# A change to a kernel

A Trainium2 kernel in raw Bass. Each change is traced through the code before it is run; then its result is given, and at the end why.

## The inputs

From the reference program:

~~~python
D_MODEL = 1024
BATCH = 1
SEQ = 512
DEPTH = 2
N_MIXERS = 4
D_FF = 2816
NORM_EPS = 1e-6
N_SUBLAYERS = 3
N_ADA = 3 * N_SUBLAYERS
POOL_WINDOWS = (2, 4, 8, 16)
POOL_GROUP = D_MODEL // len(POOL_WINDOWS)
POOL_MAX_W = max(POOL_WINDOWS)
FOX_HEADS = 16
FOX_HEAD_DIM = D_MODEL // FOX_HEADS
FOX_BLOCK = 128
S5_GROUP = 16
S5_GROUPS = D_MODEL // S5_GROUP
S5_STATE = 64
S5_DT_MIN = 1e-3
S5_DT_MAX = 1e-1
CONV_WIDTH = 3
LAYERS_PER_MIXER = tuple(len(range(m, DEPTH, N_MIXERS)) for m in range(N_MIXERS))
HEAD_DIM = 64
A_HEADS = 8
B_HEADS = 4
DILATED_CONFIGS = ((128, 1), (512, 4), (2048, 16))
MAX_WINDOW = 2048
Q_BLOCK = 128
A_WIDTH = A_HEADS * HEAD_DIM
B_QK_WIDTH = B_HEADS * 2 * HEAD_DIM
B_V_WIDTH = B_HEADS * 2 * HEAD_DIM
ATTN_IN = 3 * A_WIDTH + 2 * B_QK_WIDTH + B_V_WIDTH
ATTN_OUT = A_WIDTH + B_V_WIDTH
ATTN_SPLITS = (A_WIDTH, 2 * A_WIDTH, 3 * A_WIDTH, 3 * A_WIDTH + B_QK_WIDTH, 3 * A_WIDTH + 2 * B_QK_WIDTH)
LRU_WIDTH = D_MODEL
LRU_BLOCKS = 8
def setup_inputs(seed=0):
    out = dict(first_inputs(seed))
    for name, value in second_inputs(seed + 1).items():
        if name != "x":
            out[name + "_2"] = value
    return out
def setup_inputs(seed=0):
    import zlib
    import numpy as np
    out = dict(_drawn_inputs(seed))
    spreads = {}
    factors = {'norm_g': 3.893,
     'pool_scale': 3.228,
     'fox_q_gain': 8.0,
     'fox_k_gain': 8.0,
     'attn_norm_2': 3.626,
     'a_q_norm_2': 32.708,
     'a_k_norm_2': 40.372,
     'b_q_norm_2': 7.292,
     'b_k_norm_2': 7.352,
     'b_sub_norm_2': 157.857,
     'b_lam_q1_2': 32.448,
     'b_lam_k1_2': 200.0,
     'rec_norm_2': 20.439,
     'rec_conv_b_2': 13.783,
     'rec_gate_a_b_2': 58.646,
     'rec_gate_x_b_2': 57.278,
     'ffn_norm_2': 18.45,
     'ffn_conv_b_2': 31.924}
    for name, (base, spread) in spreads.items():
        noise = np.random.default_rng([zlib.crc32(name.encode()), seed]).standard_normal(out[name].shape)
        drawn = base * np.exp(spread * noise) if base else spread * noise
        out[name] = __import__('jax').numpy.asarray(drawn.astype(out[name].dtype))
    for name, factor in factors.items():
        out[name] = (out[name] * factor).astype(out[name].dtype)
    return out
~~~

## The kernel

This version passes the check below. Parts that the changes do not touch are left out, as marked.

~~~python
from contextlib import ExitStack, nullcontext
import numpy as np
import concourse.bass as bass
from concourse import mybir
F32, F32R, BF16, I32 = mybir.dt.float32, mybir.dt.float32r, mybir.dt.bfloat16, mybir.dt.int32
ALU = mybir.AluOpType
ACT = mybir.ActivationFunctionType
S, D, KT = 512, 1024, 8
DFF, FFN2 = 2816, 3072
NSUB = 6
ADA = 3 * D
EPS = 1e-6
RING = 4
HEADS, HD = 16, 64
MASKED = -1e30
RSQRT_SEED = float(0x5F3759DF)
SEG = [0, 128, 384, 768, 1280]
# ... lines 18 to 24 stand in the diff
T_COMBINED = ((4, True), (7, True), (6, False))
T_AHEAD = {True: ((2, True), (3, False), (0, False), (1, True), (2, False)), False: ((2, True), (3, True), (0, False))}
TURN_BANK = 5
SECOND = (4, 5, 6, 7, 0, 1, 2, 3)
COMBINED = 4
SUM_SLOT = 3
HALF = S // 2
STAT = 256
FULL_TILES = {"start": 4, "ffn": 2, "poolmix": 0, "project": 1}
BAND = 144
NBAND = 4 * 2 * BAND
NADA = 24
ADA_RING = 3
LOG1P = [1 / 3, 1 / 5, 1 / 7, 1 / 9, 1 / 11, 1 / 13, 1 / 15]
_COLS = [("adab", NSUB * 24), ("ng", NSUB * KT), ("cond", KT), ("pscale", KT), ("attn_norm", KT), ("rec_norm", KT),
         ("ffn_norm", 2 * KT), ("fq", 1), ("fk", 1), ("aq", 1), ("ak", 1), ("bq", 1), ("bk", 1), ("bsub", 1),
         ("bf", 1), ("ffnconv", 2 * 12 * 4 * 4), ("recconv", KT * 5), ("gbias", KT * 2), ("aparam", KT),
         ("lam", 256)]
COL, NCOL = {}, 0
for _n, _w in _COLS:
    COL[_n] = NCOL
    NCOL += _w
ADA_ORDER = [(0, j) for j in range(16, NADA)] + [(s, j) for s in range(1, NSUB) for j in range(NADA)]
ADA_BY = {0: 8 + 2 * NADA, 2: 8 + 4 * NADA, 3: 8 + 5 * NADA}
def tail_signals(nt, full):
    order = [(t, None) for t in range(full)] + [(t, h) for h in range(2) for t in range(full, 4)]
    at, n = {}, 0
    for t, h in order:
        by_chunk = h != 0 and (t + 1) * nt % 8 == 0
        n += not by_chunk
        at[t, h] = by_chunk, (t + 1) * nt // 8 if by_chunk else n
    return order, at, n
def cols(h):
    return slice(0, S) if h is None else slice(HALF * h, HALF * h + HALF)
def x_parts(nm):
    full = 4 + nm["full"]
    return [(k, None) for k in range(full)] + [(k, h) for h in range(2) for k in range(full, KT)]
def h_parts(nm):
    m = nm["m"]
    return [(k, h) for h in range(2) for k in range(m)] + [(k, None) for k in range(m, KT)]
def make_plan(upto=None):
    seq = [("start", {})]
    for s in range(NSUB):
        seq.append(("norm", dict(s=s)))
        if s == 1:
            seq.append(("poolmix", dict(s=s)))
        elif s == 4:
# ... lines 72 to 86 left out
    for i, (kind, f) in enumerate(seq):
# ... lines 88 to 99 left out
        elif kind == "ffn":
# ... lines 101 to 110 left out
        elif kind == "poolmix":
            add.update(c=2, g=4, x=10)
        elif kind == "attproj":
            add.update(c=24 + f["fox"], g=6, q=4)
        elif kind == "attend":
            add.update(g=1, a=HEADS, o=KT - 1)
        elif kind == "project":
            add.update(c=8, g=2, x=9, td=tail_signals(8 - f["ahead"], full)[2])
        elif kind == "rec":
            add.update(c=8 + 2 + 8, g=2 + 4 + 2, o=KT)
        elif kind == "finish":
# ... lines 122 to 124 left out
    for st, after in zip(plan, plan[1:] + [None]):
# ... lines 126 to 129 left out
def build(nc, A, out, upto=None):
    plan, NCH = make_plan(upto)
    ctx = ExitStack()
    with ctx:
# ... lines 134 to 182 left out
        QB = arena[:, 0:4096].rearrange("p (k t) -> p k t", k=KT)
        KB = arena[:, 4096:8192].rearrange("p (k t) -> p k t", k=KT)
        VB = arena[:, 8192:12288].rearrange("p (k c) -> p k c", k=4)
        XIN = QB.rearrange("p k t -> p (k t)").rearrange("p (a c) -> p a c", a=4)
        ROOT0 = WK[:, 3, :]
        SH0 = HT[:, 1, :]
        ADA0 = arena[:, 4096:12288].rearrange("p (a c) -> p a c", a=8)
        condb = acc[:, 1, 0:1024]
        ada_tiles = [acc[:, 1, 1024:2048], acc[:, 1, 2048:3072], piece[:, 0:1024]]
        accf = acc[:, :, :].rearrange("p a c -> p (a c)")
        SP_ = accf[:, 0:5120].rearrange("p (s c) -> p s c", s=4)
        OT = accf[:, 5120:6144].rearrange("p (s q w) -> p s q w", s=2, q=4)
        OT_flat = lambda pair: OT[:, pair % 2, :, :].rearrange("p q w -> p (q w)")
        TB = [TBb[:, :], piece[:, 0:1280], TBa[:, 0, :], TBa[:, 1, :]]
        SQ_JUNK = piece[:, 1280:1536].bitcast(BF16).rearrange("p (q w) -> p q w", q=4)
        ZT = arena[:, 0:4096].rearrange("p (a c) -> p a c", a=4)
        acc_tiles = acc[:, :, :].rearrange("p a c -> p (a c)").rearrange("p (k t) -> p k t", k=12)
        spare_tiles = piece[:, :].rearrange("p (k t) -> p k t", k=3)
        def lru_r(t):
            o = (4096 if t < 4 else 10240) + 512 * (t % 4)
            return arena[:, o:o + 512]
        def lru_i(t):
            return acc_tiles[:, t, :]
        def lru_t(t):
            if t >= 6:
                return bands[:, 512 * (t % 2):512 * (t % 2) + 512]
            return (SG, PR, HT)[t // 2][:, t % 2, :]
        def lru_a(t):
            return arena[:, 512 * (t - 2):512 * (t - 2) + 512] if 2 <= t < 6 else spare_tiles[:, t % 2, :]
        XOUT = acc_tiles[:, 0:8, :].rearrange("p k t -> p (k t)").rearrange("p (a c) -> p a c", a=4)
        lru_x = spare_tiles[:, 2, :]
        def gelu_at(i):
            return acc_tiles[:, 8:12, :] if i == 0 else WK[:, :, :]
        PS = [ctx.enter_context(nc.psum_tensor(f"PS{i}", [128, 4, 512], F32)) for i in range(2)]
        def plain(fox, i):
            return fox or i >= COMBINED
        def tile_of(fox, i):
            return i if fox else SECOND[i]
        def before(pair, a, b):
            n = min(max(pair - PAIRS, 0), COMBINED)
            return a * (pair - n) + b * n
        def t_rounds(fox, i):
            if i == 0:
                return T_AHEAD[fox]
            return T_FIRST if fox else T_PLAIN if plain(fox, i) else T_COMBINED
# ... lines 228 to 234 stand in the diff
        raw_full = [sem(f"raw_full{r}") for r in range(RING)]
        ada0_in = [sem(f"ada0_in{i}") for i in range(8)]
        ada_in = [sem(f"ada_in{i}") for i in range(ADA_RING)]
        bias_in = [sem(f"bias_in{i}") for i in range(4)]
        hi_done, lo_done, chunk_used, bank_free = (sem(n) for n in (
            "hi_done", "lo_done", "chunk_used", "bank_free"))
        ident_in, cond_in, mods_in, rest_in, bands_in = (sem(n) for n in (
            "ident_in", "cond_in", "mods_in", "rest_in", "bands_in"))
        x_in = [sem(f"x_in{i}") for i in range(2)]
        ones_done, identb_done, bonesr_done, first_squares, x_copied, root_kept = (sem(n) for n in (
            "ones_done", "identb_done", "bonesr_done", "first_squares", "x_copied", "root_kept"))
        x_copied_vec, x_copied_late = (sem(n) for n in ("x_copied_vec", "x_copied_late"))
        cond_act, cond_wide, cond_done, ada0_step, ada_step = (sem(n) for n in (
            "cond_act", "cond_wide", "cond_done", "ada0_step", "ada_step"))
        xt_done, x_ready, sq_ready, sq_added, sq_used, mean_ready = (sem(n) for n in (
            "xt_done", "x_ready", "sq_ready", "sq_added", "sq_used", "mean_ready"))
        tile_done = sem("tile_done")
        seed_ready, root_ready, rb_ready = (sem(n) for n in (
            "seed_ready", "root_ready", "rb_ready"))
        ht_done, hh_done, h_ready, vec_step, act_step = (sem(n) for n in (
            "ht_done", "hh_done", "h_ready", "vec_step", "act_step"))
        gate_act, act_hi, a_ready, conv_base, tap_done, prod = (sem(n) for n in (
            "gate_act", "act_hi", "a_ready", "conv_base", "tap_done", "prod"))
        qk_square, qk_stat, qk_var, qk_root, qk_done, v_half = (sem(n) for n in (
            "qk_square", "qk_stat", "qk_var", "qk_root", "qk_done", "v_half"))
        qk_hi, qk_lo, f_read, f_wide = (sem(n) for n in ("qk_hi", "qk_lo", "f_read", "f_wide"))
        f_neg, f_exp, f_log, cum_done, cum_out = (sem(n) for n in (
            "f_neg", "f_exp", "f_log", "cum_done", "cum_out"))
        score_done, s_ready, p_ready, tr_done, pt_act, pt_vec = (sem(n) for n in (
            "score_done", "s_ready", "p_ready", "tr_done", "pt_act", "pt_vec"))
        pv_done, pv_read, sub_normed, o_turned, o_kept, o_hi, o_ready = (sem(n) for n in (
            "pv_done", "pv_read", "sub_normed", "o_turned", "o_kept", "o_hi", "o_ready"))
        bias_masked, rz_ready, combined, sub_summed, rz_spread, rz_copied = (sem(n) for n in (
            "bias_masked", "rz_ready", "combined", "sub_summed", "rz_spread", "rz_copied"))
        pool_step, sub_root = (sem(n) for n in ("pool_step", "sub_root"))
        lam_dot, lam_exp, sp_neg, sp_exp = (sem(n) for n in (
            "lam_dot", "lam_exp", "sp_neg", "sp_exp"))
        mixed, mixed_all, pooled = (sem(n) for n in ("mixed", "mixed_all", "pooled"))
        rc_base, rc_tap, rc_conv, rc_hi, rc_ready = (sem(n) for n in (
            "rc_base", "rc_tap", "rc_conv", "rc_hi", "rc_ready"))
        gate_used, gates_done, tanh_done, exp_done, t_read, root_done = (sem(n) for n in (
            "gate_used", "gates_done", "tanh_done", "exp_done", "t_read", "root_done"))
        ix_late = sem("ix_late")
        ix_done, y_done, gelu_ready, y_prod, y_hi = (sem(n) for n in (
# ... lines 279 to 292 left out
        def o_tile(fox, i):
            return OW[:, tile_of(fox, i), :]
# ... lines 295 to 302 left out
        def _(sp):
# ... lines 304 to 310 left out
            def load(c, slot):
                sp.dma_start(raw[:, slot, :], A["stream"][c, :, :]).then_inc(raw_full[slot], 16)
# ... lines 313 to 352 left out
        def _(pl):
# ... lines 354 to 364 left out
            for st in plan:
                if st["kind"] == "attend":
                    if st["fox"]:
                        pl.wait_ge(rest_in, 48)
                        pl.wait_ge(cum_done, 1)
                        for qt in range(4):
                            pl.dma_start(negcum[:, SEG[qt]:SEG[qt + 1]], HT[0:HEADS, 0, 0:128 * (qt + 1)]).then_inc(cum_out, 16)
                        pl.wait_ge(cum_out, 64)
                    for i in range(PAIRS):
# ... lines 374 to 378 left out
                        for u in range(2):
                            h, slot = 2 * tile_of(st["fox"], i) + u, 2 * (pair % 2) + u
                            if st["fox"]:
                                pl.dma_start(TB[slot], negcum[h:h + 1, :].broadcast_to((128, SEG[4]))).then_inc(bias_in[slot], 16)
                            else:
                                table = h if h < 8 else 8 + (h - 8) // 2
                                pl.dma_start(TB[slot], A["alibi"][table, :, :]).then_inc(bias_in[slot], 16)
                        for u in range(2) if st["fox"] else ():
                            slot = 2 * (pair % 2) + u
                            pl.wait_ge(bias_in[slot], 16 * (i // 2 + 1))
                            for qt in range(4):
                                diagonal = TB[slot][:, SEG[qt + 1] - 128:SEG[qt + 1]]
# ... lines 391 to 417 left out
        def _(act):
# ... lines 419 to 452 left out
            def square(nm, k, h=None):
# ... lines 454 to 460 left out
                slot = (i - 1) % 3 if i >= 1 and k else SUM_SLOT
                F(WK[:, slot, cols(h)], X[:, k, cols(h)], ACT.Square).then_inc(sq_ready, 1)
# ... lines 463 to 506 left out
            def pair_exp(pair, i, rounds):
                n = 0
                for rnd, qts in enumerate(ROUNDS):
                    for u in range(2):
                        for qt in qts:
# ... lines 512 to 514 left out
                            slot = 2 * (pair % 2) + u
# ... lines 516 to 518 left out
                            seg = SP_[:, slot, SEG[qt]:SEG[qt + 1]]
                            F(seg, seg, ACT.Exp, bias=NM[:, slot, qt:qt + 1], scale=-1.0,
                              accum_out=Z[:, slot, qt:qt + 1]).then_inc(p_ready, 1)
            def keep_turned(i, g):
                act.wait_ge(o_turned, i + 1)
                F(o_tile(False, i), attend_bank(TURN_BANK, g), ACT.Copy, scale=gains[:, 6:7]).then_inc(o_kept, 1)
            def o_high(p0, n, fox):
                if plain(fox, n):
                    act.wait_ge(pv_read, p0 + n + 1)
                else:
                    act.wait_ge(o_kept, n + 1)
                F(HH[:, tile_of(fox, n), :], o_tile(fox, n), ACT.Copy).then_inc(o_hi, 1)
            def turned_copies(pair, i, fox, g):
# ... lines 532 to 534 left out
                for r, (bank, mine) in enumerate(t_rounds(fox, i)):
                    n = min(4, 10 * (1 + plain(fox, i)) - m)
                    if mine:
                        act.wait_ge(tr_done, before(pair, 5, 3) + r + 1)
                        F(PTS[:, m:m + n, :], attend_bank(bank, g)[:, 0:128 * n], ACT.Copy).then_inc(pt_act, 1)
                    m += n
            def hidden_group(st, e, g, c_end, cv, j, dt, it):
# ... lines 542 to 544 left out
                else:
                    for t in range(4):
                        col = COL["ffnconv"] + ((st["conv"] * 12 + j) * 4 + t) * 4
                        if isinstance(it, int):
                            w2, b = par[:, col + 2:col + 3], par[:, col + 3:col + 4]
                        else:
                            w2 = par[:, bass.ds(it * 32 + (col + 2), 1)]
                            b = par[:, bass.ds(it * 32 + (col + 3), 1)]
# ... lines 553 to 561 left out
            for st in plan:
# ... lines 563 to 594 left out
                elif kind == "ffn":
# ... lines 596 to 631 left out
                elif kind == "poolmix":
# ... lines 633 to 641 left out
                elif kind == "project":
# ... lines 643 to 645 left out
                elif kind == "attproj":
# ... lines 647 to 695 left out
                elif kind == "attend":
                    p0, fox = st["a"] // 2, st["fox"]
                    for i in range(2, PAIRS + 2):
                        if i < PAIRS:
                            pair_exp(p0 + i, i, (0,))
                        if plain(fox, i - 2):
                            act.wait_ge(rz_spread, before(p0 + i - 1, 1, 0))
                            if i >= 4:
                                act.wait_ge(pv_read, p0 + i - 3)
                            if not fox:
                                act.wait_ge(o_turned, min(i - 3, COMBINED))
                            F(OT_flat(p0 + i - 2), attend_bank(spread_bank(i - 2), g), ACT.Copy).then_inc(rz_copied, 1)
                        if i == 4 and not fox:
                            keep_turned(0, g)
                        if i < PAIRS:
                            pair_exp(p0 + i, i, (1,))
                        if i == PAIRS:
                            o_high(p0, 0, fox)
                            o_high(p0, 1, fox)
                        if i <= PAIRS:
                            turned_copies(p0 + i - 1, i - 1, fox, g)
                        if i < PAIRS:
                            pair_exp(p0 + i, i, (2,))
                        if not plain(fox, i - 2):
                            b = p0 + i - 2
                            act.wait_ge(pv_read, b + 1)
# ... lines 722 to 725 left out
                            for qt in range(4):
                                F(SQ_JUNK[:, qt, :], OT[:, b % 2, qt, :], ACT.Square, accum_out=SZ[:, b % 2, qt:qt + 1])\
# ... lines 728 to 732 left out
                elif kind == "rec":
                    c0, g0 = c, g
                    def rec_base(t):
                        col = COL["recconv"] + t * 5
                        F(WK[:, t % 4, :], PS[(g0 + t // 4) % 2][:, t % 4, :], ACT.Identity, bias=par[:, col + 4:col + 5],
                          scale=par[:, col + 3:col + 4]).then_inc(rc_base, 1)
# ... lines 739 to 827 left out
                elif kind == "finish":
# ... lines 829 to 831 left out
                elif kind == "start":
# ... lines 833 to 842 left out
        def _(dve):
            at = dict(split=0, step=0, ada=0)
            TT, TS, STT = nc.vector.tensor_tensor, nc.vector.tensor_scalar, nc.vector.scalar_tensor_tensor
# ... lines 846 to 849 left out
            def split(c, dc=0):
                r = c % RING
                dve.wait_ge(hi_done, dc + (c + 1))
                TT(wl[:, r, :], raw[:, r, :], wh[:, r, :].bitcast(F32), ALU.subtract).then_inc(lo_done, 1)
# ... lines 854 to 857 left out
            def rsqrt(y, v, t, last=None):
                link(TS(y.bitcast(I32), v.bitcast(I32), -0.5, RSQRT_SEED, ALU.mult, ALU.add))
                for i in range(3):
                    link(TT(t, v, y, ALU.mult))
# ... lines 862 to 867 left out
            def log1p_half(w, e, z, p):
                link(TS(z, e, 2.0, None, ALU.add))
                link(nc.vector.reciprocal(z, z))
                link(TT(w, e, z, ALU.mult))
                link(TT(z, w, w, ALU.mult))
# ... lines 873 to 878 left out
            def late_constants():
# ... lines 880 to 882 left out
                TT(sp4[:, 0, :], sp4[:, 0, :], P("aparam", 0, KT), ALU.min).then_inc(sp_neg, 1)
# ... lines 884 to 896 left out
                link(TT(lam[:, 4:5], lam[:, 3:4], lam[:, 2:3], ALU.subtract))
                link(TS(lam[:, 5:6], lam[:, 4:5], -0.2, None, ALU.add))
            def add_out(st, g, c_end, first, gate):
                dve.wait_ge(chunk_used, c_end)
                for t in range(4):
                    k = first + t
                    x, p = X[:, k, :], PS[g % 2][:, t, :]
                    if gate is None:
                        ins = TT(x, p, x, ALU.add)
# ... lines 906 to 913 left out
            def ada0_done(k):
                dve.wait_ge(ada0_step, 2 * k + 2)
                shift, scale = mod[:, 0, k:k + 1], mod[:, 0, 8 + k:9 + k]
                TT(shift, shift, P("adab", k), ALU.add)
# ... lines 918 to 923 left out
            def first_mean(nm):
                dve.wait_ge(first_squares, 8)
                link(TT(st4[:, 0, :], st4[:, 3, :], st4[:, 4, :], ALU.add))
# ... lines 927 to 947 left out
            def add_square(nm, k, h=None):
# ... lines 949 to 953 left out
                TT(total, total, WK[:, (i - 1) % 3, cols(h)], ALU.add).then_inc(sq_added, 1)
# ... lines 955 to 959 left out
            def norm_root(nm, h):
# ... lines 961 to 963 left out
                link(TT(t_, v, y, ALU.mult))
# ... lines 965 to 975 left out
            def h_lo(nm, j):
# ... lines 977 to 981 left out
                else:
                    TT(hl, ht, hh, ALU.subtract).then_inc(h_ready, 1)
            def norm_head(nm, add_x):
# ... lines 985 to 994 left out
                elif nm["full"] == 2:
# ... lines 996 to 1036 left out
            def modulation(s):
                lo = 16 if s == 0 else 0
                link(TT(mod[:, s, lo:24], mod[:, s, lo:24], P("adab", 24 * s + lo, 24 - lo), ALU.add))
# ... lines 1040 to 1044 left out
                if s == 1:
                    link(TT(gate, gate, P("pscale", 0, KT), ALU.mult))
            def tilewise_tail(st, c, g, nt, gate):
# ... lines 1048 to 1054 left out
                def add_x(k, h=None):
# ... lines 1056 to 1061 left out
                    if gate is None:
                        ins = TT(x, p, x, ALU.add)
# ... lines 1064 to 1072 left out
            def pair_scores(pair, i, fox, g, rounds):
                if 0 in rounds and i >= 2:
                    dve.wait_ge(tr_done, before(pair - 1, 5, 3))
                for rnd, qts in enumerate(ROUNDS):
                    for u in range(2) if rnd in rounds else ():
                        slot = 2 * (pair % 2) + u
                        if rnd == 0 and fox:
                            dve.wait_ge(bias_masked, 2 * pair + u + 1)
                        elif rnd == 0:
                            dve.wait_ge(bias_in[slot], 16 * (4 + i // 2 + 1))
                        dve.wait_ge(score_done, 6 * pair + 2 * rnd + u + 1)
                        for qt in qts:
                            w, o = 128 * (qt + 1), (128 if qt == 2 else 0)
                            nc.vector.tensor_tensor_reduce(
                                SP_[:, slot, SEG[qt]:SEG[qt + 1]], attend_bank(u + 2 * (rnd == 0), g)[:, o:o + w],
                                TB[slot][:, SEG[qt]:SEG[qt + 1]], -1.0, 3e38,
                                ALU.add, ALU.min, NM[:, slot, qt:qt + 1]).then_inc(s_ready, 1)
            def pair_sums(pair, i, fox):
                slot = 2 * (pair % 2)
                dve.wait_ge(p_ready, 8 * pair + 8)
                if plain(fox, i):
                    link(nc.vector.reciprocal(rz[:, slot:slot + 2, :], Z[:, slot:slot + 2, :]))
                    nc.vector.tensor_copy(rz_wide(fox, i).rearrange("p (q u f) -> p u q f", q=4, u=2),
                                          rz[:, slot:slot + 2, :].unsqueeze(3).broadcast_to((128, 2, 4, 64)))\
                        .then_inc(rz_ready, 1)
                    return
                link(nc.vector.reciprocal(rz[:, slot + 1, :], Z[:, slot + 1, :]))
                link(STT(rz[:, slot + 1, :], rz[:, slot + 1, :], lam[:, 5:6], Z[:, slot, :], ALU.mult, ALU.mult))
                for qt in (3, 2, 1, 0):
                    first, second = (SP_[:, slot + u, SEG[qt]:SEG[qt + 1]] for u in range(2))
                    STT(first, second, rz[:, slot + 1, qt:qt + 1], first, ALU.mult, ALU.add).then_inc(combined, 1)
                nc.vector.reciprocal(rz[:, slot, :], Z[:, slot, :]).then_inc(rz_ready, 1)
            def o_low(p0, n, fox):
                k = tile_of(fox, n)
                dve.wait_ge(o_hi, p0 + n + 1)
                TT(HL[:, k, :], o_tile(fox, n), HH[:, k, :].bitcast(F32), ALU.subtract)\
                    .then_inc(o_ready if n < KT - 1 else bank_free, 1)
            def turned_copies(pair, i, fox, g):
# ... lines 1111 to 1113 left out
                for r, (bank, on_act) in enumerate(t_rounds(fox, i)):
                    n = min(4, 10 * (1 + plain(fox, i)) - m)
                    if not on_act:
                        dve.wait_ge(tr_done, before(pair, 5, 3) + r + 1)
                        nc.vector.tensor_copy(PTS[:, m:m + n, :], attend_bank(bank, g)[:, 0:128 * n]).then_inc(pt_vec, 1)
                    m += n
            def hidden_group(st, e, g, cv, j, dt, it):
                dve.wait_ge(a_ready, e + 1 + it * 2)
                if st["conv"] is None:
                    dve.wait_ge(gate_act, e + 1 + it * 2)
                    TT(PR[:, :, :], SG[:, :, :], PS[g % 2][:, 2:4, :], ALU.mult).then_inc(bank_free, 1)
                else:
                    for tap in (1, 0):
                        sh = 2 - tap
                        for t in range(4):
                            col = COL["ffnconv"] + ((st["conv"] * 12 + j) * 4 + t) * 4 + tap
                            w = par[:, col:col + 1] if isinstance(it, int) else par[:, bass.ds(it * 32 + col, 1)]
# ... lines 1131 to 1135 left out
                            elif t == 3:
                                ins.then_inc(bank_free, 1)
                    dve.wait_ge(gate_act, e + 1 + it * 2)
                    TT(PR[:, :, :], SG[:, :, :], WK[:, 2:4, :], ALU.mult).then_inc(prod, 1)
# ... lines 1140 to 1142 left out
                TT(dst, PR[:, :, :], hi.bitcast(F32), ALU.subtract).then_inc(a_ready, 1)
            for st in plan:
# ... lines 1145 to 1159 left out
                elif kind == "norm":
# ... lines 1161 to 1204 left out
                elif kind == "ffn":
# ... lines 1206 to 1208 left out
                    ada = ADA_BY.get(st["gate"])
# ... lines 1210 to 1250 left out
                elif kind == "poolmix":
# ... lines 1252 to 1271 left out
                elif kind == "project":
# ... lines 1273 to 1277 left out
                elif kind == "attproj":
                    for i in range(4):
                        c += 4
                        if st["fox"] and i == 0:
# ... lines 1282 to 1290 left out
                            TT(mn, PS[(g + 1) % 2][32:32 + HEADS, 0, :], mn, ALU.add).then_inc(f_read, 1)
                            dve.wait_ge(f_read, 1)
                            link(TS(w, mn, -1.0, None, ALU.mult))
                            TT(z, w, mn, ALU.min).then_inc(f_neg, 1)
# ... lines 1295 to 1298 left out
                            link(TT(p, m, e_, ALU.subtract))
# ... lines 1300 to 1305 left out
                        for t in range(4):
                            dve.wait_ge(qk_hi, 4 * q + t + 1)
                            TT(SL[:, t, :], WK[:, t, :], SH[:, t, :].bitcast(F32), ALU.subtract).then_inc(qk_lo, 1)
                        for p in range(2):
# ... lines 1310 to 1314 left out
                            link(TT(t, SG[:, :, :], y, ALU.mult))
                            link(STT(t, t, -0.5, y, ALU.mult, ALU.mult))
                            link(STT(t, t, 1.5, y, ALU.add, ALU.mult))
                            d = dst[:, 2 * p:2 * p + 2, :]
                            STT(d, d, gain, t, ALU.mult, ALU.mult).then_inc(qk_done, 1)
                            split_until(c + RING + 2 + p)
                        g += 1
                    split_until(c + 4 + RING - 1)
                    dve.wait_ge(chunk_used, c + 4)
                    nc.vector.tensor_copy(VB[:, 0:2, 0:512], PS[g % 2][:, 0:2, :]).then_inc(v_half, 1)
                    dve.wait_ge(v_half, 2 if st["fox"] else 6)
                    dve.sem_inc(bank_free, 1)
                    split_until(c + 4 + RING)
                    pair, fox = st["a"] // 2, st["fox"]
                    pair_scores(pair, 0, fox, g + 2, (0, 1))
                    split_until(c + 5 + RING)
                    pair_scores(pair, 0, fox, g + 2, (2,))
                    split_until(c + 6 + RING)
                    pair_scores(pair + 1, 1, fox, g + 2, (0, 1))
                    pair_sums(pair, 0, fox)
                    pair_scores(pair + 1, 1, fox, g + 2, (2,))
                    turned_copies(pair, 0, fox, g + 2)
                    split_until(c + 7 + RING)
                    dve.wait_ge(chunk_used, c + 8)
                    nc.vector.tensor_copy(VB[:, 0:2, 512:1024], PS[(g + 1) % 2][:, 0:2, :]).then_inc(v_half, 1)
                    dve.wait_ge(v_half, 4 if st["fox"] else 8)
                    dve.sem_inc(bank_free, 1)
                elif kind == "attend":
                    p0, fox = st["a"] // 2, st["fox"]
                    for i in range(2, PAIRS + 2):
                        b = p0 + i - 2
                        if i < PAIRS:
                            pair_scores(p0 + i, i, fox, g, (0, 1))
                        if i <= PAIRS and not plain(fox, i - 1):
                            pair_sums(p0 + i - 1, i - 1, fox)
                        if not plain(fox, i - 2):
                            dve.wait_ge(pv_done, b + 1)
                            dve.wait_ge(rz_ready, b + 1)
                            if i >= 4:
                                dve.wait_ge(o_turned, i - 3)
                            TT(OT[:, b % 2, :, :], attend_bank(6, g).rearrange("p (q w) -> p q w", q=4),
                               rz[:, 2 * (b % 2), :].unsqueeze(2).broadcast_to((128, 4, 128)), ALU.mult).then_inc(pv_read, 1)
                        if i <= PAIRS and plain(fox, i - 1):
                            pair_sums(p0 + i - 1, i - 1, fox)
                        if i >= PAIRS:
                            o_low(p0, 2 * (i - PAIRS), fox)
                            o_low(p0, 2 * (i - PAIRS) + 1, fox)
# ... lines 1362 to 1368 stand in the diff
                            turned_copies(p0 + i - 1, i - 1, fox, g)
                        if 3 <= i and not plain(fox, i - 3):
                            ot, slot = OT[:, (b - 1) % 2, :, :], (b - 1) % 2
                            dve.wait_ge(sub_root, i - 3 + 1)
                            TT(ot, ot, RS[:, slot, :].unsqueeze(2).broadcast_to((128, 4, 128)), ALU.mult).then_inc(sub_normed, 1)
                    for n in range(4, KT):
                        o_low(p0, n, fox)
                elif kind == "rec":
                    c0 = c
                    def y_lo(t):
                        dve.wait_ge(y_hi, t + 1)
                        TT(HL[:, t, :], gelu_at(t // 4)[:, t % 4, :], HH[:, t, :].bitcast(F32), ALU.subtract)\
                            .then_inc(o_ready, 1)
                    def rec_tap(t, tap):
                        sh, col = 3 - tap, COL["recconv"] + t * 5 + tap
                        if tap == 2:
                            dve.wait_ge(rc_base, t + 1)
                        else:
                            dve.wait_ge(rc_tap, (4 * (1 - tap) + t + 1) if t < 4 else 2 * t + 1 + (1 - tap))
                        y = WK[:, t % 4, sh:S]
                        STT(y, PS[(g0 + t // 4) % 2][:, t % 4, 0:S - sh], par[:, col:col + 1], y, ALU.mult, ALU.add)\
                            .then_inc(rc_tap if tap else rc_conv, 1)
                    def rec_lo(t):
                        dve.wait_ge(rc_hi, t + 1)
                        TT(AL[:, t, :], WK[:, t % 4, :], AH[:, t, :].bitcast(F32), ALU.subtract).then_inc(rc_ready, 1)
                    g0 = g
                    split_until(c + 4 + RING)
                    for tap in (2, 1, 0):
                        for t in range(4):
                            rec_tap(t, tap)
                    dve.wait_ge(rc_conv, 4)
                    dve.sem_inc(bank_free, 1)
                    for t in range(4):
                        rec_lo(t)
                    for t in range(4, KT):
                        split_until(c + 4 + (t - 3) + RING - 1)
                        for tap in (2, 1, 0):
                            rec_tap(t, tap)
                        if t > 4:
                            rec_lo(t - 1)
                    dve.wait_ge(rc_conv, KT)
                    dve.sem_inc(bank_free, 1)
                    rec_lo(KT - 1)
                    ca, cb, cd = c0 + 8, c0 + 13, c0 + 18
                    def decay(t):
# ... lines 1414 to 1424 left out
                    def scan(t):
                        dve.wait_ge(*((ix_done, 2 * t + 2) if t < 4 else (ix_late, t - 3)))
                        link(TT(lru_r(t), lru_r(t), lru_i(t), ALU.mult))
                        nc.vector.tensor_tensor_scan(lru_i(t), lru_a(t), lru_r(t), 0.0, ALU.mult, ALU.add).then_inc(y_done, 1)
                    def gated_input(t):
                        dve.wait_ge(gates_done, 2 * t + 2)
                        TT(lru_i(t), lru_i(t), WK[:, t % 4, :], ALU.mult).then_inc(ix_late, 1)
                    def gated_output(t):
# ... lines 1433 to 1435 left out
                        TT(gel, lru_i(t), gel, ALU.mult).then_inc(y_prod, 1)
# ... lines 1437 to 1476 left out
                elif kind == "finish":
                    for a in range(4):
# ... lines 1479 to 1481 left out
                        TT(o, PS[(g + 1) % 2][:, a, :], o, ALU.add).then_inc(out_vec, 1)
        @block.tensor
        def _(pe):
            MM = nc.tensor.matmul
            def unit(c, half, g, operands, first, last, dc=0, swap=False, lo_after=None, signal=None, after_halves=False):
# ... lines 1487 to 1511 left out
                elif signal:
# ... lines 1513 to 1529 left out
            def group(c, g, n, tiles, ready=None, inserts=None, dc=0, dg=0, swap=False, skip_after=99, nm=None, read=None):
# ... lines 1531 to 1534 left out
                elif m:
                    halved_units(c, g, nm, inserts, skip_after)
                elif g >= 2:
# ... lines 1538 to 1550 left out
            def halved_units(c, g, nm, inserts, skip_after):
                ps, m = PS[g % 2], nm["m"]
                for h in range(2):
                    for k in range(m):
                        cc, at_ = c + k // 2 + (k > skip_after), nm["h"] + h * m + k + 1
# ... lines 1556 to 1562 left out
                        pe.wait_ge(hh_done, at_)
# ... lines 1564 to 1568 left out
                        pe.wait_ge(h_ready, at_)
# ... lines 1570 to 1656 left out
                            mm = MM(PS[g % 2][:, a, :], l, x, start=(k == 0 and i == 0), stop=(k == nt - 1 and i == 2))
                        if k == nt - 1:
                            mm.then_inc(tile_done, 1)
                    if k % 2 and k < nt - 1:
                        mm.then_inc(chunk_used, 1)
                    if k == 4:
                        turn_back(g + 1, 0)
                    if k == 8:
                        turn_back(g + 1, 1)
            def tilewise(st, c, g, nt, operand, begun=False):
                nm, behind = st["next"], 0
                sums_at, root_at = (5, 9) if begun else (6, 11)
                order, signals, _ = tail_signals(nt, st["full"])
                pe.wait_ge(bank_free, g - 1)
                for t, h in order:
                    if h == 1:
                        pe.wait_ge(x_ready, x_count(nm, x_parts(nm).index((4 + t, 0))))
                    for k in range(nt):
                        b = t * nt + k
                        r = (c + b // 8) % RING
                        if b % 8 == 0 or k == 0:
                            pe.wait_ge(lo_done, c + b // 8 + 1)
                        if h == 1 and behind == sums_at:
                            pe.wait_ge(bank_free, nm["g"] - 1)
                            square_sums(nm, 0)
                        if h == 1 and behind == root_at:
                            spread_root(nm, 0)
                        behind += h == 1
                        xh, xl = (x[:, cols(h)] for x in operand(t, k))
                        w = slice(128 * (b % 8), 128 * (b % 8) + 128)
                        for i, (l, x) in enumerate(((wh[:, r, w], xh), (wh[:, r, w], xl), (wl[:, r, w], xh))):
                            mm = MM(PS[g % 2][:, t, cols(h)], l, x, start=(k == 0 and i == 0 and not begun),
                                    stop=(k == nt - 1 and i == 2), skip_group_check=True)
                        if b % 8 == 7 and h != 0:
                            mm.then_inc(chunk_used, 1)
                    if nm and not signals[t, h][0]:
                        mm.then_inc(tile_done, 1)
            def score_mms(pair, k, g, rounds):
                for rnd, qts in enumerate(ROUNDS):
                    for qt in qts if rnd in rounds else ():
                        w, o = 128 * (qt + 1), (128 if qt == 2 else 0)
                        for u in range(2):
                            rows = slice(64 * u, 64 * u + 64)
                            mm = MM(attend_bank(u + 2 * (rnd == 0), g)[:, o:o + w], QB[rows, k, 128 * qt:128 * qt + 128],
                                    KB[rows, k, 0:w], start=True, stop=True, skip_group_check=True)
# ... lines 1702 to 1731 stand in the diff
                            mm = MM(bank[:, 128 * qt:128 * qt + 128], PTS[:, at_, :], VB[:, kt, col:col + 128],
                                    start=(kt == 0), stop=(kt == qt), skip_group_check=True)
                mm.then_inc(pv_done, 1)
# ... lines 1735 to 1741 stand in the diff
                    if not plain(fox, i):
                        pe.wait_ge(combined, 4 * i + (1, 3, 4)[r])
                    if bank == 6 and r < 3 and pair >= 1:
                        pe.wait_ge(pv_read, pair)
                    if r == 4 and fox:
                        pe.wait_ge(pt_act, before(pair, 2, 2) + 1)
                    if r == 3 and not fox:
                        pe.wait_ge(pt_act, before(pair, 2, 2) + 1)
                    if r == 4 and not fox:
                        pe.wait_ge(pt_vec, before(pair, 3, 1) + 1)
                    for m, (u, kt, qt) in enumerate(blocks[4 * r:4 * r + 4]):
                        mm = nc.tensor.transpose(attend_bank(bank, g)[:, 128 * m:128 * m + 128],
                                                 SP_[:, 2 * (pair % 2) + u, SEG[qt] + 128 * kt:SEG[qt] + 128 * kt + 128],
                                                 ident[:, :])
                    mm.then_inc(tr_done, 1)
            def turn_pair(pair, i, fox, g):
                pe.wait_ge(sub_normed, i + 1)
                if i:
                    pe.wait_ge(o_kept, i)
                for qt in range(4):
                    mm = nc.tensor.transpose(attend_bank(TURN_BANK, g)[:, 128 * qt:128 * qt + 128],
                                             OT[:, pair % 2, qt, :], ident[:, :])
                mm.then_inc(o_turned, 1)
            def h_tile(k, j):
                return HH[:, k, :], HL[:, k, :]
            def a_tile(k, j):
                return AH[:, k, :], AL[:, k, :]
            for st in plan:
                kind, c, g, n = st["kind"], st["c"], st["g"], st["n"]
                h_ready_at = lambda k: [(h_ready, st["h"] - KT + k + 1)]
                nm = plan[plan.index(st) - 1] if kind in ("ffn", "attproj", "rec", "poolmix") else None
                if kind == "start":
                    pe.wait_ge(ident_in, 16)
                    pe.wait_ge(cond_act, 1)
                    for i in range(KT):
                        o = 128 * (i % 4)
                        mm = nc.tensor.transpose(PS[1][:, 2 + i // 4, o:o + 128], P("cond", i).broadcast_to((128, 128)),
                                                 ident[:, :])
                    mm.then_inc(cond_wide, 1)
                    for k in range(KT):
                        if k % 4 == 0:
                            pe.wait_ge(x_in[k // 4], 16)
                        if k == 6:
                            pe.wait_ge(cond_done, 1)
                        for a in range(4):
# ... lines 1787 to 1789 left out
                elif kind == "norm":
# ... lines 1791 to 1796 left out
                elif kind == "ffn":
                    e = st["e"]
                    c_last = c + sum(4 * ng + nt for ng, nt in st["halves"])
                    for ng, nt in st["halves"]:
# ... lines 1801 to 1815 left out
                        for half in range(2):
                            if half == 1 and c + nt // 2 == c_last and st is plan[-2]:
                                last_rows(st, c, g, nt)
                            elif half == 1 and c + nt // 2 == c_last:
# ... lines 1820 to 1824 left out
                elif kind == "poolmix":
# ... lines 1826 to 1874 left out
                elif kind == "attproj":
# ... lines 1876 to 1884 left out
                    def forget(c=c, g=g):
# ... lines 1886 to 1888 left out
                        r, bank = (c + 3) % RING, PS[(g + 1) % 2][:, 0, :]
                        for k in range(KT):
                            MM(bank[0:48, :], wh[:, r, 128 * k:128 * k + 48], HH[:, k, :], start=(k == 0), stop=False,
                               skip_group_check=True)
                            mm = MM(bank[0:HEADS, :], wh[:, r, 128 * k:128 * k + HEADS], HL[:, k, :], start=False,
# ... lines 1894 to 1896 left out
                    for i in range(6):
# ... lines 1898 to 1905 left out
                        else:
                            if i == 5:
                                def scores(pair, i, rounds, s_read, g=g, fox=st["fox"], q=st["q"]):
                                    def go():
# ... lines 1910 to 1914 left out
                                        score_mms(pair, tile_of(fox, i), g + 1, rounds)
# ... lines 1916 to 1927 left out
                elif kind == "attend":
                    p0, fox = st["a"] // 2, st["fox"]
                    for i in range(2, PAIRS + 2):
                        if i == 2:
                            pe.wait_ge(pt_act, before(p0 + 1, 2, 2))
                            pe.wait_ge(pt_vec, before(p0 + 1, 3, 1))
                        if i < PAIRS:
                            pe.wait_ge(s_ready, 8 * (p0 + i) - 6)
                            score_mms(p0 + i, tile_of(fox, i), g, (0,))
                            pe.wait_ge(s_ready, 8 * (p0 + i))
                            score_mms(p0 + i, tile_of(fox, i), g, (1,))
# ... lines 1939 to 1943 left out
                        if i < PAIRS:
                            pe.wait_ge(s_ready, 8 * (p0 + i) + 6)
                            score_mms(p0 + i, tile_of(fox, i), g, (2,))
                        if i <= PAIRS:
                            transposes(p0 + i - 1, i - 1, fox, g)
                elif kind == "project":
                    if st["src"] == "attend":
                        ga = g - 1
                        attended = plan[plan.index(st) - 1]
                        read = pv_read, attended["a"] // 2 + PAIRS
# ... lines 1954 to 1973 left out
                elif kind == "rec":
# ... lines 1975 to 1988 left out
def _pack(inp):
# ... lines 1990 to 1997 left out
    def tilewise(w, c):
        nk = w.shape[0] // 128
        blocks = [rows(w, k)[:, c + 128 * j:c + 128 * j + 128] for j in range(4) for k in range(nk)]
        for i in range(0, len(blocks), 4):
            units.append(np.concatenate(blocks[i:i + 4], 1))
# ... lines 2003 to 2095 left out
def _tables():
# ... lines 2097 to 2104 left out
    for h in range(12):
        c = count if h < 8 else causal * 1
        b = np.where(c > 0, np.log(np.maximum(c, 1)) - slopes[h].astype(np.float64) * dist, MASKED)
        for qt in range(4):
            alibi[h, :, SEG[qt]:SEG[qt + 1]] = b[128 * qt:128 * qt + 128, 0:128 * (qt + 1)]
# ... lines 2110 to 2124 left out
~~~

## The check

Each version is built for the chip and then run in the instruction-level simulator with its race detector on. The run must end, and the outputs must be finite and agree with the reference within bounds. A version can fail by a data race, a semaphore race, a deadlock, NaN or inf, wrong values, a read of memory that it has not written, or a refusal by the build. The simulator fills memory that was never written with NaN and refuses most reads of bytes that still belong to an earlier tile.

## Change 1, to the kernel above

~~~diff
--- before.py
+++ after.py
@@ -18,7 +18,7 @@
 PAIRS = HEADS // 2
 ROUNDS = ((3,), (0, 2), (1,))
 BLOCKS = [(kt, qt) for kt in range(4) for qt in range(kt, 4)]
-KT_AT = (0, 4, 7, 9)
+KT_AT = (0, 8, 14, 18)
 BLOCKS_BY_QUERY = [(0, 3), (1, 3), (2, 3), (3, 3), (0, 2), (1, 2), (2, 2), (0, 1), (1, 1), (0, 0)]
 T_FIRST = ((4, True), (5, False), (6, False), (7, True), (4, False))
 T_PLAIN = ((4, True), (6, False), (7, False), (4, True), (6, False))
@@ -228,7 +228,9 @@
         def rz_wide(fox, i):
             return QB[:, tile_of(fox, i), :]
         def spread_bank(i):
-            return 0 if i >= PAIRS - 2 else 7
+            return {PAIRS - 2: 0, PAIRS - 1: 3}.get(i, 7)
+        def value_bank(fox, i):
+            return {PAIRS - 2: 1, PAIRS - 1: 2}.get(i, 6)
         def attend_bank(b, g):
             return PS[(g + b // 4) % 2][:, b % 4, :]
         negcum = nc.dram_tensor("negcum", (HEADS, SEG[4]), F32, kind="Internal").ap()
@@ -1362,7 +1364,7 @@
                         if plain(fox, i - 2):
                             dve.wait_ge(pv_done, b + 1)
                             dve.wait_ge(rz_copied, before(b + 1, 1, 0))
-                            TT(o_tile(fox, i - 2), attend_bank(6, g), OT_flat(b), ALU.mult).then_inc(pv_read, 1)
+                            TT(o_tile(fox, i - 2), attend_bank(value_bank(fox, i - 2), g), OT_flat(b), ALU.mult).then_inc(pv_read, 1)
                         if i < PAIRS:
                             pair_scores(p0 + i, i, fox, g, (2,))
                         if i <= PAIRS:
@@ -1702,30 +1704,33 @@
                             if qt == qts[-1]:
                                 mm.then_inc(score_done, 1)
             def value_mms(pair, i, fox, g):
-                bank, slot, col = attend_bank(6, g), 2 * (pair % 2), 128 * tile_of(fox, i)
-                if i < PAIRS - 2:
-                    pe.wait_ge(pt_act, before(pair + 1, 2, 2))
+                bank, slot, col = attend_bank(value_bank(fox, i), g), 2 * (pair % 2), 128 * tile_of(fox, i)
                 if plain(fox, i):
                     pe.wait_ge(rz_ready, pair + 1)
                     if i >= PAIRS - 2:
                         pe.wait_ge(s_ready, 8 * (pair - i + PAIRS))
-                    elif not fox:
+                    else:
+                        pe.wait_ge(pt_act, before(pair, 2, 2) + 2)
                         pe.wait_ge(pt_vec, before(pair, 3, 1) + 2)
                     for qt in range(4):
                         t = slice(128 * qt, 128 * qt + 128)
                         mm = nc.tensor.transpose(attend_bank(spread_bank(i), g)[:, t], rz_wide(fox, i)[:, t], ident[:, :])
                     mm.then_inc(rz_spread, 1)
-                if i >= PAIRS - 2:
-                    pe.wait_ge(pt_act, before(pair + 1, 2, 2))
-                pe.wait_ge(pt_vec, before(pair + 1, 3, 1))
                 if plain(fox, i):
                     for kt in range(4):
+                        drained = kt if i >= PAIRS - 2 else 3
+                        if kt == 0 or i >= PAIRS - 2:
+                            pe.wait_ge(pt_act, before(pair, 2, 2) + min(drained + 1, 2))
+                            pe.wait_ge(pt_vec, before(pair, 3, 1) + min(drained + 1, 3))
                         for u in range(2):
-                            at_, n = 10 * u + KT_AT[kt], 4 - kt
+                            n = 4 - kt
+                            at_ = KT_AT[kt] + n * u
                             mm = MM(bank[64 * u:64 * u + 64, 128 * kt:512], VB[:, kt, col + 64 * u:col + 64 * u + 64],
                                PTS[:, at_:at_ + n, :].rearrange("p n q -> p (n q)"), start=(kt == 0), stop=(kt == 3),
                                skip_group_check=True)
                 else:
+                    pe.wait_ge(pt_act, before(pair + 1, 2, 2))
+                    pe.wait_ge(pt_vec, before(pair + 1, 3, 1))
                     for qt in range(4):
                         for kt in range(qt + 1):
                             at_ = BLOCKS_BY_QUERY.index((kt, qt))
@@ -1735,7 +1740,7 @@
             def transposes(pair, i, fox, g):
                 if plain(fox, i):
                     pe.wait_ge(p_ready, 8 * pair + 8)
-                    blocks = [(u, kt, qt) for u in range(2) for kt, qt in BLOCKS]
+                    blocks = [(u, kt, qt) for k in range(4) for u in range(2) for kt, qt in BLOCKS if kt == k]
                 else:
                     blocks = [(0, kt, qt) for kt, qt in BLOCKS_BY_QUERY]
                 for r, (bank, _) in enumerate(t_rounds(fox, i)):
~~~

### Trace

1. Hunks in order.
- `KT_AT` becomes (0, 8, 14, 18): offsets of key-tile blocks in `PTS`.
- `spread_bank` gives pair 6 bank 0, pair 7 bank 3, others 7. New `value_bank` gives pair 6 bank 1, pair 7 bank 2, others 6.
- The DVE product `TT(o_tile(...), attend_bank(value_bank(...)), OT_flat(b))` follows the value bank.
- `value_mms` changes its bank, splits its `pt_act`/`pt_vec` waits per `kt` for pairs 6 and 7, and computes `at_ = KT_AT[kt] + n*u`.
- `transposes` orders plain blocks by kt, then u.

2. Block layout. `BLOCKS` with kt outer and qt from kt to 3 has 4, 3, 2, 1 entries. The new list holds kt 0: u0 at 0-3, u1 at 4-7; kt 1: u0 8-10, u1 11-13; kt 2: u0 14-15, u1 16-17; kt 3: 18 and 19. `KT_AT[kt] + n*u` gives 0/4, 8/11, 14/16, 18/19. The producer and consumer agree on all 20 slots, and qt ascends as the output slice `128*kt:512` needs. The operand slice `PTS[:, at_:at_+n, :]` ends at 20 at most. The combined branch keeps `BLOCKS_BY_QUERY` on both sides.

3. Which copy fills which slot? The five rounds hold slots 0-3, 4-7, 8-11, 12-15, 16-19. In `T_FIRST`, `T_PLAIN` and `T_AHEAD[True]` the flags are ACT, DVE, DVE, ACT, DVE. So `pt_act` +1 means 0-3, +2 means 12-15; `pt_vec` +1 means 4-7, +2 means 8-11, +3 means 16-19.

4. Are the staged waits enough for pairs 6 and 7?
- kt 0 waits act +1, vec +1: slots 0-7, all it reads.
- kt 1 waits act +2, vec +2: slots 0-15, and it reads 8-13.
- kt 2 waits act `min(3, 2)` = 2, vec +3: all slots.
- kt 3 waits the same and reads 18-19.
Each read is covered, and the copies still running touch other bytes of `PTS`.

5. Bases of the counts. For fox pair 6, `before(6,2,2)` = 12, so kt 0 waits 13 and the last 14; vec 18 gives 19, 20, 21. For the second layer pair 12 (i = 4), n = 4: act 24+2 = 26 equals `before(13,2,2)`; vec 28+3 = 31 equals `before(13,3,1)` = 27+4. Pair 15: act 30+2, vec 37+3 = 40 = `before(16,3,1)`. No value exceeds what is incremented.

6. Pairs below 6 that are plain. The old leading `pt_act` wait moved inside `else` as +2, and fox gains a vec +2 wait. The spread bank is 7, used by round 3 (ACT) in fox and round 2 (DVE) in `T_PLAIN`; both are drained by these waits. At kt 0, `drained` = 3 gives act +2, vec +3, so bank 6 is drained before the value matmuls. The added fox wait needs `turned_copies` of that same pair, which the DVE issues one trip earlier; it closes no cycle.

7. Combined pairs. The waits `before(pair+1,2,2)` and `before(pair+1,3,1)` now stand in the `else`, ahead of the first MM. Nothing precedes them there, since the spread is only for plain pairs. The removed waits are therefore all present on that path.

8. Are banks 0-3 free for pairs 6 and 7? Scores use banks 2, 3 for round 0 and 0, 1 after. The retained wait is `s_ready >= 8*(pair - i + PAIRS)`, which is 64 for fox and 128 for the second layer. Each pair yields 8 increments, one per (u, qt), attached to the reading instruction, so every score read of the stage has finished. It is on the PE queue ahead of both the spread and the value matmuls. No later score round is issued: `i < PAIRS` ends at pair 7.

9. Two-engine bank conflicts at the end. ACT copies bank 0 while PE writes bank 1; ACT copies bank 3 while PE writes 2. All are distinct banks. The Trainium skill's PSUM page says that two engines collide only on one bank and quadrant, so these overlaps are clean. The DVE product waits `pv_done` b+1, attached to the last matmul, and `rz_copied`. It has one PSUM input, its other being `OT_flat` in SBUF, as the same page requires.

10. Accumulation. In banks 1 and 2 the first matmul for each u has `start=(kt == 0)` over columns 0-511 of its 64 partitions. That covers quadrants 0-1 and 2-3 separately, so neither clears the other, and stale score data is overwritten. Later kt add onto set bits.

11. Transposes of pair 7 after `value_mms` of pair 6. They reuse banks 4-7. Pair 6's kt 3 waits demand all its copies, so bank 4 (fox round 4) is drained. Round 2's `pv_read >= pair` is stricter than needed now; DVE issues that product before `turned_copies` of pair 7 at trip 8, so it is reached. For earlier pairs the same wait also covers the bank 7 copy, since the product waits `rz_copied`.

12. Progress in the last trips. ACT at trip 8 needs `rz_spread` of pair 6, which needs `rz_ready` (DVE trip 7) and all `s_ready` (also trip 7). DVE at trip 8 does `pair_sums`, two `o_low`, the product, then copies. ACT does `o_high` after its spread copy. PE's pair 7 spread needs `rz_ready` of trip 8, and its value matmuls then need the copies of trip 8. `OT` reuse keeps `pv_read` p0+i-3. No cycle appears.

13. After the stage. `project` takes `read = pv_read, attended["a"] // 2 + PAIRS`. The count 8 or 16 implies that the pair 7 product, hence banks 2 and 3, is finished. With two groups in `project`, banks 0-3 belong to its second, and `tilewise` waits `bank_free >= g - 1`, raised by `o_low` with n = 7, after that product. Lines 1954 to 1973, holding any work begun ahead in banks 0-3, are left out; if they relied only on bank 0 being busy, banks 1-3 could be exposed. The printed lines do not show that.

14. Weighing. Layout, counts and bank ownership agree, and no printed line fails. The riskiest new access is the pair 7 value matmul into bank 2, closed behind by `pe.wait_ge(s_ready, 8 * (pair - i + PAIRS))` and ahead by the `pv_read` and `bank_free` waits. The forecast is a pass, with a data race against unseen early projection work as the remaining risk.

Verdict before the run: it passes the check (chance of passing: 77 in 100).

### Result

The version passed the check. It also gave the right result on a Trainium2 chip.

## Why change 1 passed

A near version failed with a data race:

~~~text
PsumBankConflict: PSUM bank conflict (core 0): PE WRITE(PS0) and the earlier DVE READ(PS0) both use PSUM bank 2, partitions 0-31, and nothing orders them: the earlier instruction is DVE instruction #1154 and engine PE is only synchronized with DVE instructions through #1153.
Prior Instruction I-6236 : DVE TensorCopy wait:S[tr_done]>=33 out=[dt.float32@PTS_set+1024:[[2560, 128], [1, 512]]] in=[dt.float32@PS0_set+1024:[[2048, 128], [1, 512]]]  update:S[pt_vec]++1
[cut]
~~~

From that version to this one:

~~~diff
--- before.py
+++ after.py
@@ -229,5 +229,7 @@
             return QB[:, tile_of(fox, i), :]
         def spread_bank(i):
-            return 0 if i >= PAIRS - 2 else 7
+            return {PAIRS - 2: 0, PAIRS - 1: 3}.get(i, 7)
+        def value_bank(fox, i):
+            return {PAIRS - 2: 1, PAIRS - 1: 2}.get(i, 6)
         def attend_bank(b, g):
             return PS[(g + b // 4) % 2][:, b % 4, :]
@@ -1363,5 +1365,5 @@
                             dve.wait_ge(pv_done, b + 1)
                             dve.wait_ge(rz_copied, before(b + 1, 1, 0))
-                            TT(o_tile(fox, i - 2), attend_bank(6, g), OT_flat(b), ALU.mult).then_inc(pv_read, 1)
+                            TT(o_tile(fox, i - 2), attend_bank(value_bank(fox, i - 2), g), OT_flat(b), ALU.mult).then_inc(pv_read, 1)
                         if i < PAIRS:
                             pair_scores(p0 + i, i, fox, g, (2,))
@@ -1703,5 +1705,5 @@
                                 mm.then_inc(score_done, 1)
             def value_mms(pair, i, fox, g):
-                bank, slot, col = attend_bank(6, g), 2 * (pair % 2), 128 * tile_of(fox, i)
+                bank, slot, col = attend_bank(value_bank(fox, i), g), 2 * (pair % 2), 128 * tile_of(fox, i)
                 if plain(fox, i):
                     pe.wait_ge(rz_ready, pair + 1)
@@ -1717,6 +1719,8 @@
                 if plain(fox, i):
                     for kt in range(4):
-                        pe.wait_ge(pt_act, before(pair, 2, 2) + min(kt + 1, 2))
-                        pe.wait_ge(pt_vec, before(pair, 3, 1) + min(kt + 1, 3))
+                        drained = kt if i >= PAIRS - 2 else 3
+                        if kt == 0 or i >= PAIRS - 2:
+                            pe.wait_ge(pt_act, before(pair, 2, 2) + min(drained + 1, 2))
+                            pe.wait_ge(pt_vec, before(pair, 3, 1) + min(drained + 1, 3))
                         for u in range(2):
                             n = 4 - kt
~~~

The easiest place to break was the staged wait for the last two pairs. At kt 0 it asks only for `pt_act` +1 and `pt_vec` +1, so later copies may still be reading transposes out of PSUM.

The near version shows this. Its DVE copy waits `tr_done` >= 33, which is 5*6+3: fox pair 6, round 2. Its output starts at element 1024, so it fills slots 8-11. Its source PS0+1024 is PSUM bank 2, which is `attend_bank(6, g)`. There the value matmul also wrote bank 6, and its kt 0 wait asked for `pt_vec` 18+1 = 19, the round 1 copy. PE was therefore synchronized through #1153 but not #1154. The PE writer is not printed; it is likely pair 6's first value matmul. The `PTS` slots it read were ready, but the bank it wrote was not.

This version closes it twice. `value_bank` sends pairs 6 and 7 to banks 1 and 2, which no copy of those pairs reads; `s_ready` has drained the score reads there. Plain pairs still on bank 6 take `drained` = 3, hence `pt_vec` +3.

The rule, two engines on one bank and quadrant must be ordered, is on the PSUM page and in the message.

The trace in hindsight. The forecast was right. Steps 6 and 8 decided it: step 6 found that "bank 6 is drained before the value matmuls" for the earlier pairs, and step 8 that the scores in banks 0-3 are finished for pairs 6 and 7. Step 4 tested the staged waits only against `PTS` slots, and step 9 did not list the DVE copies still reading bank 6, so in the trace the near version's hazard is closed only by joining steps 1, 6 and 8.

Step 11 is false for the second layer: "Round 2's `pv_read >= pair`" holds for fox, but `T_PLAIN` has bank 6 at round 1. Its order of pair 7's transposes after pair 6's values rested on left-out lines.

The simulator's pass leaves no reported conflict from the unseen early projection work of step 13.

To carry over. When a wait for operand slots is split so that matmuls start earlier, check also that every copy still outstanding reads a different PSUM bank from the one the matmul writes.
